# A change to a kernel

A Trainium2 kernel in raw Bass. Each change is traced through the code before it is run; then its result is given, and at the end why.

## The inputs

From the reference program:

~~~python
D_MODEL = 1024
BATCH = 1
SEQ = 256
DEPTH = 2
HEAD_DIM = 64
N_HEADS = 4
BRANCH_WIDTH = N_HEADS * HEAD_DIM
N_BRANCHES = 4
Q_BLOCK = 128
RMS_EPS = 1e-6
DSW_PATTERNS = ((128, 1), (512, 4), (2048, 16))
MLA_Q_RANK = 192
MLA_KV_RANK = 128
MLA_NOPE_DIM = 64
MLA_ROPE_DIM = 32
MLA_V_DIM = 64
ROPE_THETA = 10000.0
NSA_CMP_BLOCK = 32
NSA_CMP_STRIDE = 16
NSA_CMP_HIDDEN = 128
NSA_SEL_BLOCK = 64
NSA_TOP_N = 16
NSA_WINDOW = 512
NSA_KV_DIM = 64
NSA_FORCE_SCORE = 1e9
N_ALIBI_HEADS = 8
D_IN = sum(w for _, w in IN_SPLITS)
N_MIXERS = 2
N_ATTN_LAYERS = (DEPTH + 1) // 2
N_RWKV_LAYERS = DEPTH // 2
DA_HEADS = 8
DA_HEAD_DIM = D_MODEL // (2 * DA_HEADS)
DA_QBLOCK = 128
RMS_EPS_2 = 1e-5
RW_HEAD = 64
RW_HEADS = D_MODEL // RW_HEAD
RW_DECAY_LORA = max(32, int(round(1.8 * D_MODEL ** 0.5 / 32)) * 32)
RW_AAA_LORA = max(32, int(round(1.8 * D_MODEL ** 0.5 / 32)) * 32)
RW_MV_LORA = max(32, int(round(1.3 * D_MODEL ** 0.5 / 32)) * 32)
RW_GN_EPS = 64e-5
MOE_GROUPS = 4
def setup_inputs(seed=0):
    out = dict(first_inputs(seed))
    for name, value in second_inputs(seed + 1).items():
        if name != "x":
            out[name + "_2"] = value
    return out
def setup_inputs(seed=0):
    import zlib
    import numpy as np
    out = dict(_drawn_inputs(seed))
    spreads = {}
    factors = {'mla_q_norm': 7.563,
     'mla_kv_norm': 4.418,
     'nsa_b1': 8.0,
     'nsa_b2': 6.786,
     'b_merge': 8.0,
     'attn_subln_g_2': 6.259,
     'rw_w1_2': 8.0,
     'rw_w2_2': 8.0,
     'rw_a0_2': 5.66,
     'rw_k_k_2': 8.0,
     'rw_k_a_2': 7.034,
     'rw_lnx_g_2': 22.492,
     'rw_lnx_b_2': 24.318,
     'moe_rg_b_2': 8.0,
     'moe_re_b_2': 8.0}
    for name, (base, spread) in spreads.items():
        noise = np.random.default_rng([zlib.crc32(name.encode()), seed]).standard_normal(out[name].shape)
        drawn = base * np.exp(spread * noise) if base else spread * noise
        out[name] = __import__('jax').numpy.asarray(drawn.astype(out[name].dtype))
    for name, factor in factors.items():
        out[name] = (out[name] * factor).astype(out[name].dtype)
    return out
~~~

## The kernel

This version passes the check below. Parts that the changes do not touch are left out, as marked.

~~~python
import math
from contextlib import ExitStack
import numpy as np
import concourse.bass as bass
from concourse import mybir
F = mybir.dt.float32
ALU = mybir.AluOpType
ACT = mybir.ActivationFunctionType
AX = mybir.AxisListType.X
ADD, SUB, MUL, MAX, MIN = ALU.add, ALU.subtract, ALU.mult, ALU.max, ALU.min
P = 128
S = 256
D = 1024
NT = 2
KT = 8
# ... lines 16 to 22 left out
OWN = 5400
# ... lines 24 to 39 left out
        for tt in range(NT):
# ... lines 41 to 50 left out
    for tt in range(NT):
# ... lines 52 to 83 left out
class Done:
    def __init__(self, sem):
        self.sem, self.n, self.at, self.known = sem, 0, {}, False
# ... lines 87 to 99 left out
        self.at[name] = self.n
    def __call__(self, name):
        return self.sem, self.at[name] if self.known else 1
# ... lines 103 to 110 left out
    engine = None
# ... lines 112 to 142 left out
class Chunks:
    def __init__(self, sems):
        self.sems, self.at = sems, {}
    def landed(self, name):
        k, _, count = self.at.get(name, (0, None, 16))
        return self.sems[k], count
# ... lines 149 to 154 left out
def flat(a):
    return a.rearrange("p k s -> p (k s)")
# ... lines 157 to 164 left out
def wcols(ap, kt, w):
    return ap[:, 0:kt * w].rearrange("p (k n) -> p k n", k=kt)
def quarters(w):
    return [[w[:, 4 * k:4 * k + 4, 256 * n:256 * n + 256] for k in range(2)] for n in range(2)]
# ... lines 169 to 171 left out
def area(p, i):
    return p[:, 256 * i:256 * i + 256].rearrange("p (k s) -> p k s", k=2)
def memory(nc, T, out, ctx):
# ... lines 175 to 181 left out
    m.dve, m.act, m.pool, m.pe = Done(sem("dve_done")), Done(sem("act_done")), Done(sem("pool_done")), Done(sem("pe_done"))
    m.engines = (m.dve, m.act, m.pool, m.pe)
    m.ps = Slots([ctx.enter_context(nc.psum_tensor(f"ps{i}", [P, 1024], F))[:, :] for i in range(4)])
# ... lines 185 to 187 left out
    m.hsum = [m.extra[0][:, 512 * i:512 * i + 512].rearrange("p (k s) -> p k s", k=4) for i in range(4)]
# ... lines 189 to 196 left out
    m.hT = sb("hT", 2 * D).rearrange("p (k s) -> p k s", k=KT)
    m.mT = sb("mT", 2 * D).rearrange("p (k s) -> p k s", k=KT)
    m.small, m.small_at, m.small_next = sb("small", 256), {}, 0
    arena = m.arena = sb("arena", 21868)
    at = [0]
    def carve(w):
        a = arena[:, at[0]:at[0] + w]
        at[0] += w
        assert at[0] <= 21868, at[0]
        return a
# ... lines 207 to 240 left out
    m.tfirst = arena[:, 0:at[0]]
    m.Sb, m.Pb = ([carve(512), carve(1024)] for _ in range(2))
    m.PT = [carve(1024).rearrange("p (u n) -> p u n", u=4), carve(512).rearrange("p (u n) -> p u n", u=4)]
    m.PTn = flat(m.PT[0])[:, 0:S]
# ... lines 245 to 247 left out
    f.qT, f.kT = (carve(512).rearrange("p (j s) -> p j s", j=2) for _ in range(2))
    f.v = carve(512).rearrange("p (t n) -> p t n", t=NT)
    f.tmp = carve(1024)
    f.qTc = carve(512).rearrange("p (j s) -> p j s", j=2)
    b0 = at[0]
    carve(2048)
    z0 = at[0]
    f.zb = [carve(1024), carve(512)]
    f.sgates = [a.rearrange("p a b -> p (a b)") for a in (m.mT, m.hb, m.lnr)] + [arena[:, b0:b0 + 2048]]
    at[0] = z0
    f.cq = carve(704).rearrange("p (t n) -> p t n", t=NT)
    f.cT = carve(768).rearrange("p (k s) -> p k s", k=3)
    at[0] = z0
    f.blk, f.kcv = carve(1024).rearrange("p (q a n) -> p q a n", q=32, a=2), carve(256)
    at[0] = b0
    f.qk, f.rp = (carve(512).rearrange("p (u n) -> p u n", u=16) for _ in range(2))
    f.rT, f.ksd, f.kwd = carve(256), carve(256), carve(256)
    f.vs, f.vw = (carve(128).rearrange("p (t n) -> p t n", t=NT) for _ in range(2))
    at[0] = b0
    f.cg = carve(24).rearrange("p (t n) -> p t n", t=NT)
    f.hid = carve(64).rearrange("p (a n) -> p a n", a=2)
    f.kcd, f.vcb = carve(32), carve(256)
    f.sp, f.lg = [m.Sb[1], m.Sb[0]], [m.Pb[1], m.Pb[0]]
    at[0] = 0
    d = m.diff = Memory()
# ... lines 273 to 283 stand in the diff
    e.gates, e.sel, e.pos = (carve(64).rearrange("p (t n) -> p t n", t=NT) for _ in range(3))
    e.flag, e.flag2, e.flag3, e.few, e.less = (carve(16).bitcast(mybir.dt.int32) for _ in range(5))
    e.pad = carve(1)
    e.xe = [carve(1024) for _ in range(2)]
    e.ogT = [carve(512) for _ in range(2)]
    e.oh = carve(256)
    scratch = at[0]
# ... lines 291 to 302 left out
    assert at[0] <= OWN
    at[0] = OWN
    e.lent = [carve(SLOT) for _ in range(MORE)]
    at[0] = scratch
# ... lines 307 to 311 left out
    at[0] = 0
# ... lines 313 to 322 left out
    assert at[0] <= OWN
    at[0] = OWN
    r.kT = big()
    r.own = [arena[:, at[0] + 1024 * i:at[0] + 1024 * i + 1024] for i in range(2)]
# ... lines 327 to 329 left out
    r.own += [arena[:, at[0] + 1024 * i:at[0] + 1024 * i + 1024] for i in range(4)]
    r.xa, r.lw = (big() for _ in range(2))
    r.xb, r.xc = m.mT, m.hb.rearrange("p t d -> p (t d)").rearrange("p (k s) -> p k s", k=KT)
    r.bT, r.aa = r.aT, r.kk
    r.ra = arena[:, OWN + 4096:OWN + 8192].rearrange("p (t k s) -> p t k s", t=2, k=KT)
    r.rb_btok = [arena[:, o:o + 2048].rearrange("p (t x) -> p t x", t=2) for o in (OWN + 2048, OWN + 13312)]
    r.add = [flat(r.kT)[:, 1024 * i:1024 * i + 1024] for i in range(NT)]
    r.oT = r.Lc
    r.S = [None, r.st.rearrange("p k n -> p (k n)"), tab["cz1"][:, 0:512], tab["cz1"][:, 512:1024]]
    return m
def tensor_program(t, m):
    pe, act, dve, pool = m.pe, m.act, m.dve, m.pool
    tab, idn, hT, x = m.tab, m.idn, m.hT, m.x
    ps = m.ps
    ps.restart()
    def mm(lst, name=None):
        for n, (o, l, r, first, last) in enumerate(lst):
            i = t.matmul(o, l, r, start=first, stop=last, skip_group_check=True)
            if n == len(lst) - 1:
                i.then_inc(*pe.one(name))
# ... lines 350 to 352 left out
    def mm_to(lst, count, name):
        for n, (o, l, r, first, last) in enumerate(lst):
# ... lines 355 to 357 left out
    def tr(lst, name=None):
        for n, (o, a, e) in enumerate(lst):
# ... lines 360 to 362 left out
    def tile(name, *free):
        p, old = ps.take(name, *free)
        for engine, done in old:
            t.wait_ge(*engine(done))
        return p
# ... lines 368 to 376 left out
    def attn(T, score, vals, *ready):
        def scores():
            for i in (1, 0):
                p = tile(f"{T} score{i}", (dve, f"{T} sc{i}"))
                for engine, done in ready:
                    t.wait_ge(*engine(done))
                mm(score(p, i), f"{T} score{i}")
        def turned():
            for i in (1, 0):
                p = tile(f"{T} tr{i}", (act, f"{T} pt{i}"))
                p4 = m.Pb[i][:, 0:4 * P * (i + 1)].rearrange("p (u n) -> p u n", u=4)
                t.wait_ge(*dve(f"{T} pn{i}"))
                tr([(p[:, (u * (i + 1) + s) * P:(u * (i + 1) + s + 1) * P], p4[:, u, s * P:(s + 1) * P], idn)
                    for u in range(4) for s in range(i + 1)], f"{T} tr{i}")
        def values():
            p = tile(f"{T} pv", (dve, f"{T} o"))
            for i in (1, 0):
                t.wait_ge(*act(f"{T} pt{i}"))
            mm([(head(p, h)[:, s * P:S], vals(h, s), m.PT[s][:, HORD.index(h), :], s == 0, s == 1)
                for k in range(2) for s in range(2) for h in (2 * k, 2 * k + 1)], f"{T} pv")
        return scores, turned, values
# ... lines 398 to 402 left out
    def first_layer(l):
        f, L = m.first, f"l{l} "
        qT, kT, v, gates = f.qT, f.kT, f.v, []
# ... lines 406 to 408 left out
        def tok_major(name, wn, w, kw, c0, *free):
            p = tile(L + name, *free)
            o = p.rearrange("p (t n) -> p t n", t=NT)
            t.wait_ge(*m.w.landed(L + wn))
            mm(proj_tok(hT, wcols(m.w(L + wn), KT, kw), KT, [o[:, i, 0:w] for i in range(NT)], slice(c0, c0 + w)), L + name)
        def heads_T(name, wn, kw, c0, n, *free):
            p = tile(L + name, *free)
            t.wait_ge(*m.w.landed(L + wn))
            mm(proj_T(wcols(m.w(L + wn), KT, kw), hT, KT,
                      [(p[:, i * 256:(i + 1) * 256], slice(c0 + i * P, c0 + (i + 1) * P)) for i in range(2 * n)]), L + name)
        def fill(n=2):
            for _ in range(n):
# ... lines 421 to 426 left out
                def part(i, a, b, n):
                    mm([(p[:, 256 * i + P * c:256 * i + P * c + P], a[:, k, P * c:P * c + P], b[:, k, :], k == 0, k == 3)
                        for c in range(2) for k in range(4)], f"{name} p{n}")
                if g % 2 == 0:
                    p = tile(name, (act, name + " p1"), (dve, name + " out"))
                    t.wait_ge(*m.w.landed(wn))
                    part(0, a11, b11, 1)
                    t.wait_ge(*pool(L + "hsum"))
                    t.wait_ge(*pool(name + " s2"))
                    part(1, s2, h2, 6)
                    part(2, a21, h3, 7)
                    t.wait_ge(*pool(name + " s1"))
                    part(3, s1, h1, 5)
                else:
# ... lines 441 to 443 left out
                    t.wait_ge(*pool(L + f"gate{g - 1} s4"))
                    part(3, s2, b22, 3)
        def score_qk(q, k):
            def go(p, i):
                SL = P * (i + 1)
                return [(p[:, hh * 512 + j * SL:hh * 512 + (j + 1) * SL], q[64 * hh:64 * hh + 64, j, i * P:(i + 1) * P],
                         k(hh, j)[:, 0:SL], True, True) for j in range(2) for hh in range(2)]
            return go
        def gate_T(name, wn, kw, c0):
            p = tile(L + name, (dve, L + name))
            t.wait_ge(*m.w.landed(L + wn))
            mm(proj_T(wcols(m.w(L + wn), KT, kw), hT, KT, [(p[:, 512 * n:512 * n + 256], slice(c0 + n * P, c0 + n * P + P)) for n in range(2)]),
               L + name)
        def merge(b):
            wn = L + f"branch{b}"
            w = wcols(m.w(wn), 2, D)
            for half in range(2):
                name = L + f"merge{b}{half}"
                p = tile(name, (dve, name + " out"))
                t.wait_ge(*m.w.landed(wn))
# ... lines 464 to 471 left out
        pv = tile(L + "a v", (dve, L + "a gate"))
# ... lines 473 to 484 left out
        t.wait_ge(*m.w.landed(L + "in1"))
# ... lines 486 to 491 left out
        t.wait_ge(*m.w.landed(L + "in2"))
        mm(lc[:KT], L + "b c0")
# ... lines 494 to 499 left out
        heads_T("a qk", "in0", 512, 0, 2, (act, L + "a kT"))
# ... lines 501 to 503 left out
        scores, turned, values = attn(L + "a", score_qk(qT, lambda hh, j: kT[64 * hh:64 * hh + 64, j]), place(v),
                                      (act, L + "a kT"), (dve, L + "a v"))
        scores()
        fill(1)
        gate_T("b gate", "in3", 512, 0)
        turned()
        fill(1)
        values()
        p = tile(L + "b cT", (dve, L + "b cT"))
        t.wait_ge(*dve(L + "b cq normed"))
        tr([(p[0:w, k * 256 + i * P:k * 256 + i * P + P], f.cq[:, i, o_:o_ + w], idn)
            for k, (o_, w) in enumerate(((0, 128), (128, 64), (192, 128))) for i in range(NT)], L + "b cT")
        heads_T("c q", "in3", 512, 256, 1, (act, L + "c qT"))
        w_uq, w_ukv, cT = m.w_uq[l], m.w_ukv[l], f.cT
        p = tile(L + "b qk", (act, L + "b kT"))
        t.wait_ge(*dve(L + "b cT"))
        mm([(p[:, j * 256:(j + 1) * 256], w_uq[:, 0, j * P:(j + 1) * P], cT[:, 0, :], j == 0, False) for j in range(2)]
           + [(p[:, 512 + j * 256:768 + j * 256], w_ukv[:, j * P:(j + 1) * P], cT[:, 2, :], True, True) for j in range(2)]
           + [(p[:, j * 256:(j + 1) * 256], w_uq[0:64, 1, j * P:(j + 1) * P], cT[0:64, 1, :], False, True) for j in range(2)], L + "b qk")
# ... lines 523 to 534 left out
        def score_b(p, i):
            SL, tk = P * (i + 1), slice(i * P, (i + 1) * P)
            hs = [(j, hh, slice(64 * hh, 64 * hh + 64), p[:, hh * 512 + j * SL:hh * 512 + (j + 1) * SL]) for j in range(2) for hh in range(2)]
            return ([(o, qT[r, j, tk], kT[r, j, 0:SL], j == 0, False) for j, hh, r, o in hs]
                    + [(o, f.rT[r, tk], krm[r, j, 0:SL], False, True) for j, hh, r, o in hs])
        wv = wcols(m.w(L + "in4"), KT, 396)
        p = tile(L + "c k", (act, L + "c kw"))
        t.wait_ge(*m.w.landed(L + "in4"))
        lst = [(p[:, 512 * n:512 * n + 256], wv[:, k, P * n:P * n + P], hT[:, k, :], k == 0, k == 7) for n in range(2) for k in range(KT)]
        mm(lst, L + "c k")
        scores, turned_b, values_b = attn(L + "b", score_b, place(v), (act, L + "b kT"), (dve, L + "b krm"))
        scores()
        p = tile(L + "c v", (act, L + "c g"))
        mm(proj_tok(hT, wv, KT, [p[:, i * 512:i * 512 + 140] for i in range(NT)], slice(256, 396)), L + "c v")
        fill(1)
        turned_b()
        scores, turned, values = attn(L + "s", score_qk(f.qTc, lambda hh, j: f.ksd[64 * hh:64 * hh + 64, :]), lambda h, s: f.vs[:, s, :],
                                      (act, L + "c qT"), (act, L + "c kw"), (dve, L + "c vw"))
        scores()
# ... lines 554 to 556 left out
        t.wait_ge(*m.w.landed(L + "nsa1"))
# ... lines 558 to 565 left out
        turned()
        fill(1)
        values()
        p = tile(L + "c kc", (dve, L + "c vc"))
        t.wait_ge(*dve(L + "c hid"))
        lst = [(p[64 * hh:64 * hh + 64, 0:32], m.w2n[l][:, 0, :], f.hid[:, 0, :], True, True) for hh in range(2)]
# ... lines 572 to 574 left out
        for i in (1, 0):
            tk = slice(i * P, (i + 1) * P)
            p = tile(L + f"n score{i}", (dve, L + f"n sc{i}"))
            t.wait_ge(*dve(L + "c vc"))
# ... lines 579 to 596 stand in the diff
        for s in range(2):
            w = S - s * P
            p = tile(L + f"d z{s}", (dve, L + f"d z{s}"))
            t.wait_ge(*act(L + "d kT"))
            mm([(p[:, hh * 512 + j * w:hh * 512 + (j + 1) * w], kT[64 * hh:64 * hh + 64, j, s * P:(s + 1) * P],
                 qT[64 * hh:64 * hh + 64, j, s * P:S], True, True) for j in range(2) for hh in range(2)], L + f"d z{s}")
# ... lines 603 to 606 left out
        p2 = tile(L + "d sum1", (dve, L + "d s1"))
# ... lines 608 to 614 left out
        mm([(p2[:, 0:512], tab["upp"], sp[1], True, True)], L + "d sum1")
        fill(1)
        merge(0)
        p = tile(L + "d pv", (dve, L + "y3"))
        t.wait_ge(*dve(L + "d a"))
        t.wait_ge(*dve(L + "d v"))
        mm([(head(p, h)[:, s * P:S], v[:, s, h * 64:(h + 1) * 64], f.lg[s].rearrange("p (u n) -> p u n", u=4)[:, HORD.index(h), :],
             s == 0, s == 1) for k in range(2) for s in range(2) for h in (2 * k, 2 * k + 1)], L + "d pv")
# ... lines 623 to 627 left out
        for i in range(NT):
            p = tile(L + f"out{i}", (dve, L + f"x{i}"))
            ws = [wcols(m.w(L + f"wout{half}"), KT, 512) for half in range(2)]
            for half in range(2):
                t.wait_ge(*m.w.landed(L + f"wout{half}"))
            for part in range(2):
                t.wait_ge(*dve(L + f"merged{part}"))
                lst = [(p[:, 512 * half:512 * half + 512], m.mT[:, k, i * P:(i + 1) * P], ws[half][:, k, :], k == 0, k == KT - 1)
                       for half in range(2) for k in range(4 * part, 4 * part + 4)]
                mm(lst, L + f"out{i}" if part else None)
                if i and not part:
# ... lines 639 to 646 left out
    def product(n, srcT, i, ks, *ready, halves=range(2)):
        name = f"{n} out{i}"
        if ks[0] == 0 and halves[0] == 0:
            tile(name, (dve, f"{n} ln{i}"))
            ps.held.add(ps.of[name])
            for half in range(2):
                t.wait_ge(*m.w.landed(f"{n} wo{half}"))
# ... lines 654 to 656 left out
        for half in halves:
            mm([(p[:, 512 * half:512 * half + 512], srcT[:, k, i * P:(i + 1) * P], wcols(m.w(f"{n} wo{half}"), KT, 512)[:, k, :],
                 k == 0, k == KT - 1) for k in ks], name + ("", "a")[half == 0] if ks[-1] == KT - 1 else None)
    def join(n, l, tiles):
        pe.name(f"{n} end")
        for i in tiles:
# ... lines 663 to 670 left out
            for half in range(2):
                t.wait_ge(*(second(name + " out b") if half else act(name + " out a")))
                mm([(p[:, 0:36], hT[:, k, i * P:(i + 1) * P], m.rw36[:, 36 * (KT * l + k):36 * (KT * l + k + 1)], k == 0, k == KT - 1)
                    for k in range(4 * half, 4 * half + 4)], f"moe{l} route{i}" if half else None)
            done, turned = ps(name)[:, 0:512], hT[:, 0:4, tiles[0] * P:(tiles[0] + 1) * P]
            mm([(done, idn, turned, True, True) for _ in range(2 if i == tiles[0] else 4)], f"{n} idle{i}")
    def diff_attention():
        d = m.diff
        units = [(g, i) for g in range(4) for i in (1, 0)]
        def opened(n, first, last, *free):
            if first:
                tile(n, *free)
                ps.held.add(ps.of[n])
                t.wait_ge(*m.w.landed(n))
            if last:
                ps.held.discard(ps.of[n])
            return ps(n)
        def proj_qk(name, half, *cs):
            n = f"da {name}{half}"
# ... lines 690 to 695 stand in the diff
            p = opened(n, i == 0 and ks[0] == 0, done, (act, n))
            t.wait_ge(*act(f"fn{i} out a"))
            t.wait_ge(*dve(f"fn{i} out b"))
            mm([(p[:, i * 512:(i + 1) * 512], hT[:, k, i * P:(i + 1) * P], wcols(m.w(n), KT, 512)[:, k, :], k == 0, k == KT - 1)
                for k in ks], n if done else None)
# ... lines 701 to 708 stand in the diff
            n = f"da{g}{i} "
            a = (d.Sb, d.S2)[g % 2][i][:, 0:2 * P * (i + 1)]
            p = tile(n + "tr", (act, n + "pt"))
            t.wait_ge(*dve(n + "a"))
            tr([(p[:, c * P:(c + 1) * P], a[:, c * P:(c + 1) * P], idn) for c in range(2 * (i + 1))], n + "tr")
        def values(g, i):
            n = f"da{g}{i} "
            p = tile(n + "pv", (act, n + "o"))
# ... lines 717 to 723 left out
            mm(lst, n + "pv")
# ... lines 725 to 728 left out
            tr([(p[:, (k // 2 * 4 + k % 2) * P:(k // 2 * 4 + k % 2 + 1) * P], d.o[:, i, (4 * half + k) * P:(4 * half + k + 1) * P], idn)
                for k in range(4)], name)
        def out(i, half, halves=range(2)):
            product("da", d.oT, i, range(4 * half, 4 * half + 4), act(f"da oT{i}{half} out a"), dve(f"da oT{i}{half} out b"), halves=halves)
# ... lines 733 to 740 stand in the diff
        proj_qk("q", 1, 2, 3)
        turned(*units[0])
        score(*units[2])
        proj_qk("k", 1, 0)
        values(*units[0])
        turned(*units[1])
        proj_qk("k", 1, 1)
        values(*units[1])
        score(*units[3])
        proj_qk("k", 1, 2)
        turned(*units[2])
        proj_qk("k", 1, 3)
        ps.late.add(ps.of["da k1"])
        values(*units[2])
        turned(*units[3])
        score(*units[4])
        proj_v(1, 0, range(4))
        values(*units[3])
# ... lines 759 to 761 left out
        turned(*units[4])
# ... lines 763 to 767 left out
        turned(*units[5])
        out(1, 0, (0,))
        values(*units[4])
        values(*units[5])
        turned(*units[6])
        out(1, 0, (1,))
        values(*units[6])
        turned(*units[7])
        out(0, 0, (0,))
        values(*units[7])
# ... lines 778 to 783 left out
    def moe(l):
# ... lines 785 to 801 left out
        def rest_of_first():
            for n, (o, a, b, first, last) in enumerate(gathered(psum[0][:, 512:1024], range(4, 8))):
# ... lines 804 to 807 left out
            for n, (o, a, b) in enumerate(gates_T(psum[1][:, 0:512])):
# ... lines 809 to 817 left out
        def first_round(pr, q):
            gv = wcols(m.w(M + f"{pr} gu{q}"), 2, 2 * D)
# ... lines 820 to 824 left out
            t.wait_ge(*m.w.landed(M + f"{pr} gu{q}"))
# ... lines 826 to 834 left out
        def several(pr, before, R):
# ... lines 836 to 863 left out
            dst = (psum[0][:, 512:1024], psum[1][:, 0:512], psum[1][:, 512:1024])
            def turned(r, g):
# ... lines 866 to 882 left out
            for q in range(2):
                t.wait_ge(*m.w.landed(wd[q]))
# ... lines 885 to 908 left out
        def any_number(pr, before):
# ... lines 910 to 915 left out
            for w in wg:
                t.wait_ge(*m.w.landed(w))
# ... lines 918 to 928 left out
            for w in wd:
                t.wait_ge(*m.w.landed(w))
            t.wait_ge(*dve(N + "f hid1"))
            for a in range(2):
                h3 = e.hid[a].rearrange("p (k s) -> p k s", k=4)
# ... lines 934 to 946 left out
        def up_to_cap(pr, before):
# ... lines 948 to 959 left out
            for q in range(2):
                t.wait_ge(*m.w.landed(wd[q]))
# ... lines 962 to 1024 left out
        ps.free = [((dve, M + "experts"), (act, M + "experts"))] * 2 + [((dve, M + "end"), (act, M + "experts"))] * 2
# ... lines 1026 to 1032 left out
    def rwkv():
# ... lines 1034 to 1042 left out
        def proj(name, ready, src, halves=range(2)):
            for half in halves:
                n = f"rw {name}{half}"
                p = tile(n, (act, n))
                t.wait_ge(*m.w.landed(n))
# ... lines 1048 to 1050 left out
        t.wait_ge(*m.w.landed("rw k0"))
# ... lines 1052 to 1061 left out
        t.wait_ge(*m.w.landed("rw lora1"))
        t.wait_ge(*dve("rw mix3"))
        t.wait_ge(*dve("rw mix4"))
        mm([o for k in range(KT) for o in ((p[0:64, 0:256], lv[:, k, 0:64], r.xb[:, k, :], k == 0, k == 7),
                                           (p[64:128, 512:768], lv[:, k, 64:128], r.xc[:, k, :], k == 0, k == 7))], "rw wa")
        for half in range(2):
# ... lines 1068 to 1070 left out
            t.wait_ge(*m.w.landed("rw lora2"))
# ... lines 1072 to 1104 left out
        def values(half):
# ... lines 1106 to 1108 left out
            t.wait_ge(*m.w.landed(n))
# ... lines 1110 to 1140 left out
        def turned(i, n):
# ... lines 1142 to 1284 left out
def vector_program(v, m):
    pe, act, dve, pool = m.pe, m.act, m.dve, m.pool
    tab, x, ps, sml, vcol, rrow = m.tab, m.x, m.ps, m.sml, m.vcol, m.rrow
# ... lines 1288 to 1290 left out
    def tt(o, a, b, op, name=None):
        after_own()
        v.tensor_tensor(o, a, b, op).then_inc(*dve.one(name))
    def ts(o, a, s1, s2, op0, op1, name=None):
        after_own()
        if op1 is None:
            v.tensor_scalar(o, a, s1, None, op0).then_inc(*dve.one(name))
        else:
            v.tensor_scalar(o, a, s1, s2, op0, op1).then_inc(*dve.one(name))
# ... lines 1300 to 1308 left out
    def cp(o, a, name=None):
        after_own()
        v.tensor_copy(o, a).then_inc(*dve.one(name))
# ... lines 1312 to 1316 left out
        for half in range(2):
# ... lines 1318 to 1342 left out
    def scores(n, T, p, Sb, SL, scale, bias, guard):
        s_ = Sb[:, 0:4 * SL]
        v.wait_ge(*pe(T + " score" + n))
        stt(s_.rearrange("p (a n) -> p a n", a=2), two(p, 2 * SL), scale, bias.rearrange("p (a n) -> p a n", a=2), MUL, ADD,
            f"{T} sc{n}")
        mx = sml(f"{T} mx{n}", 4)
        red(mx, s_.rearrange("p (u n) -> p u n", u=4), MAX)
        ts(mx, mx, -1.0, 1e29 if guard else None, MUL, MIN if guard else None, f"{T} mx{n}")
# ... lines 1351 to 1357 left out
    def normed(n, T, SL, guard, gated=None):
# ... lines 1359 to 1361 left out
        p4 = m.Pb[int(n)][:, 0:4 * SL].rearrange("p (u n) -> p u n", u=4)
        tt(p4, p4, bc(ri.unsqueeze(2), [P, 4, SL]), MUL, f"{T} pn{n}")
    def attn(T, was, scale, bias, into):
        def scored():
            for i in (1, 0):
                if was:
                    v.wait_ge(*act(f"{was} exp{i}"))
                scores(str(i), T, ps(f"{T} score{i}"), m.Sb[i], P * (i + 1), scale, bias(i), False)
        def summed(gated=None):
            for i in (1, 0):
                normed(str(i), T, P * (i + 1), False, gated and gated(i))
        def outputs():
            v.wait_ge(*pe(f"{T} pv"))
            into(ps(f"{T} pv")[:, 0:512].rearrange("p (k s) -> p k s", k=2), f"{T} o")
        return scored, summed, outputs
    def first_layer(l):
        f, L = m.first, f"l{l} "
# ... lines 1379 to 1401 left out
        def fill(n=1):
            for _ in range(n):
# ... lines 1404 to 1407 left out
                if g % 2 == 0:
                    v.wait_ge(*act(name + " p1"))
                    tt(c12, c11, area(p, 1), ADD)
                    v.wait_ge(*pe(name + " p5"))
# ... lines 1412 to 1414 left out
                else:
                    v.wait_ge(*pe(name + " p2"))
                    tt(c11, c11, area(p, 0), ADD)
                    v.wait_ge(*pe(name + " p3"))
# ... lines 1419 to 1426 left out
        cq, cT, qk, rp = f.cq, f.cT, f.qk, f.rp
# ... lines 1428 to 1535 left out
        v.wait_ge(*pe(L + "n pv"))
# ... lines 1537 to 1546 left out
        for s in range(2):
# ... lines 1548 to 1550 left out
            tt(zb[s], zb[s], sp[s], SUB)
# ... lines 1552 to 1558 left out
        tt(zb[0], zb[0], ps(L + "d sum0"), SUB, L + "d s0")
        v.wait_ge(*pe(L + "d sum1"))
        tt(zb[1], zb[1], ps(L + "d sum1")[:, 0:512], SUB, L + "d s1")
# ... lines 1562 to 1568 left out
        v.wait_ge(*pe(L + "d pv"))
        tt(f.yT[3], ps(L + "d pv")[:, 0:512].rearrange("p (k s) -> p k s", k=2), gate[1], MUL, L + "y3")
# ... lines 1571 to 1575 left out
    def final_norm(i):
        n = f"fn{i}"
        ss = sml(n, 1)
        v.wait_ge(*pe(f"l1 out{i}"))
        tt(x[:, i, :], x[:, i, :], ps(f"l1 out{i}"), ADD, f"l1 x{i}")
# ... lines 1581 to 1587 left out
        cp(m.hT[:, 4:8, i * P:(i + 1) * P], ps(n)[:, 512:1024].rearrange("p (k s) -> p k s", k=4), n + " out b")
    def layer_norm(n, product, rows, i, name):
# ... lines 1590 to 1596 left out
        def normed():
# ... lines 1598 to 1603 left out
            for half in range(2):
                c = slice(512 * half, 512 * half + 512)
                stt(x[:, i, c], x[:, i, c], mv[:, 0:1], m.lnr[:, 0, c], SUB, MUL)
                stt(x[:, i, c], x[:, i, c], mv[:, 1:2], m.lnr[:, 1, c], MUL, ADD, name + ("a", "")[half])
        return added, normed
    def join(n, l, rows, tiles):
# ... lines 1610 to 1620 left out
        cp(m.hT[:, 4:8, second * P:(second + 1) * P], ps(f"{n} xT{second}")[:, 512:1024].rearrange("p (k s) -> p k s", k=4), f"{n} xT{second} out b")
        route(l, tiles)
    def oT_out(n, dst, i):
        v.wait_ge(*pe(f"{n} oT{i}"))
        cp(dst[:, 4:8, i * P:(i + 1) * P], ps(f"{n} oT{i}")[:, 512:1024].rearrange("p (k s) -> p k s", k=4), f"{n} oT{i} out b")
    def diff_attention():
        d = m.diff
# ... lines 1628 to 1631 left out
            tt(d.tmp[:, 0:64], rrow("lam", 64, 128 * n), rrow("lam", 64, 128 * n + 64), MUL)
            red(lam[:, n:n + 1], d.tmp[:, 0:64], ADD, "da lam" if n else None)
        v.wait_ge(*act("da lam"))
        tt(lam[:, 2:3], lam[:, 1:2], lam[:, 0:1], SUB)
# ... lines 1636 to 1641 stand in the diff
                v.wait_ge(*pe(f"da{g - 2}{i} tr"))
            scores("", n, ps(f"da{g}{i} score"), (d.Sb, d.S2)[g % 2][i], P * (i + 1), 0.125, tab[f"cz{i}"], False)
        def back(g, i):
            n, SL = f"da{g}{i}", P * (i + 1)
# ... lines 1646 to 1653 left out
        def squares(i, half):
            o4, h4, ss = heads(i, half, d.o), heads(i, half, m.hb), sml(f"da o{i}{half}", 4)
            v.wait_ge(*act(f"da{2 * half + 1}{i} o"))
            tt(h4, o4, o4, MUL)
            red(ss, h4, ADD)
# ... lines 1659 to 1662 left out
            rec(ss, ss)
            tt(o4, o4, bc(ss.unsqueeze(2), [P, 4, 128]), MUL, f"da o{i}{half} normed")
        def oT_half(i, half):
            n = f"da oT{i}{half}"
# ... lines 1667 to 1672 stand in the diff
        squares(1, 0)
        front(*units[4])
        normed(1, 0)
        squares(0, 0)
# ... lines 1677 to 1691 left out
    def route(l, tiles):
# ... lines 1693 to 1696 left out
        def first_of(dst, val, eq, rising, n, top, op):
# ... lines 1698 to 1700 left out
            tt(dst, eq, each(e.ix, n), op)
# ... lines 1702 to 1713 left out
    def gate_in(l):
        e, M = m.moe, f"moe{l} "
        tt(e.ex[:, :, 0:4], e.lo[:, :, 0:4], bc(e.mx.unsqueeze(2), [P, 2, 4]), SUB)
        tt(e.m2, e.m2, e.m1, SUB, M + "gates in")
# ... lines 1718 to 1892 left out
        for half in range(2):
# ... lines 1894 to 1898 left out
    def rwkv():
        r = m.rw
        hT, xx, kT, kk, aT, Lc, lw, rT = m.hT, r.xx, r.kT, r.kk, r.aT, r.Lc, r.lw, r.rT
# ... lines 1902 to 1961 left out
        def masked(dst, src, key, name=None):
# ... lines 1963 to 2014 left out
        def norm(i, half, parts=(0, 1)):
            cols, heads = slice(512 * half, 512 * half + 512), slice(8 * half, 8 * half + 8)
# ... lines 2017 to 2068 left out
        for half in range(2):
# ... lines 2070 to 2077 left out
def scalar_program(s, m):
    pe, act, dve = m.pe, m.act, m.dve
    T, tab, x, ps, sml, vcol = m.T, m.tab, m.x, m.ps, m.sml, m.vcol
# ... lines 2081 to 2083 left out
    def fn(o, a, f, name=None, bias=None, scale=1.0, acc=None):
# ... lines 2085 to 2091 left out
    def cp(o, a, name=None):
        after_own()
        s.activation(o, a, ACT.Copy).then_inc(*act.one(name))
# ... lines 2095 to 2119 left out
    def first_layer(l):
        f, L, gates = m.first, f"l{l} ", []
        tmp = f.tmp
        def sigmoid_of(n, done, c0=0, t0=0):
# ... lines 2124 to 2127 left out
        def fill(n=2):
            for _ in range(n):
# ... lines 2130 to 2132 left out
                c11 = gate_quarters(f, g // 2)[0][0]
                if g % 2 == 0:
                    s.wait_ge(*pe(n_ + " p6"))
# ... lines 2136 to 2151 left out
        def turned(T):
            for i in (1, 0):
                s.wait_ge(*pe(f"{T} tr{i}"))
                p4 = ps(f"{T} tr{i}")[:, 0:512 * (i + 1)].rearrange("p (u s n) -> p u s n", u=4, s=i + 1)
                for k in range(i + 1):
                    dst = m.PT[k] if k else m.PT[0][:, :, i * P:(i + 1) * P]
# ... lines 2158 to 2177 left out
        s.wait_ge(*pe(L + "b qk"))
# ... lines 2179 to 2185 left out
        for half in range(2):
# ... lines 2187 to 2189 left out
        s.wait_ge(*dve(L + "c vw"))
# ... lines 2191 to 2204 left out
        heads_out("d q", ((f.qT, "d qT"),))
# ... lines 2206 to 2209 left out
        heads_out("d k", ((f.kT, "d kT"),))
        s.wait_ge(*pe(L + "n pv"))
        turned(L + "w")
# ... lines 2213 to 2221 left out
        s.wait_ge(*dve(L + "d s1"))
# ... lines 2223 to 2226 left out
    def final_norm(i):
        n, ss = f"fn{i}", sml(f"fn{i}", 1)
        s.wait_ge(*dve(f"l1 x{i}"))
# ... lines 2230 to 2232 left out
        tile_out(n, m.hT, i)
# ... lines 2234 to 2237 left out
    def join(n, tiles):
        act.name(f"{n} end")
        for i in tiles:
            layer_norm(f"{n}{i}")
            s.wait_ge(*pe(f"{n} xT{i}a"))
            cp(m.hT[:, 0:4, i * P:(i + 1) * P], ps(f"{n} xT{i}")[:, 0:512].rearrange("p (k s) -> p k s", k=4), f"{n} xT{i} out a")
            if i == tiles[0]:
                s.wait_ge(*pe(f"{n} xT{i}"))
                cp(m.hT[:, 4:8, i * P:(i + 1) * P], ps(f"{n} xT{i}")[:, 512:1024].rearrange("p (k s) -> p k s", k=4), f"{n} xT{i} out b")
    def rows(i):
        s.dma_start(m.lnr, T["lrows"][i]).then_inc(m.rows_landed, 16)
    def diff_attention():
        d, lam = m.diff, sml("da lam", 4)
        s.wait_ge(*dve("l1 merged1"))
# ... lines 2252 to 2259 left out
        def qk_out(name, dst, half):
            n = f"da {name}{half}"
            s.wait_ge(*pe(n))
            cp(dst[:, 4 * half:4 * half + 4, :], ps(n).rearrange("p (h s) -> p h s", h=4), n)
# ... lines 2264 to 2271 left out
        def turned(g, i):
# ... lines 2273 to 2275 left out
        def values(g, i):
            n = f"da{g}{i} "
            s.wait_ge(*pe(n + "pv"))
            cp(d.o[:, i, 2 * g * P:(2 * g + 2) * P], ps(n + "pv")[:, 0:256], n + "o")
# ... lines 2280 to 2282 left out
            fn(ss, ss, ACT.Sqrt, f"da o{i}{half} rms")
        def oT_half(i, half):
            n = f"da oT{i}{half}"
            s.wait_ge(*pe(n))
# ... lines 2287 to 2294 stand in the diff
        turned(*units[0])
        front(*units[2])
        values(*units[0])
        turned(*units[1])
        values(*units[1])
        front(*units[3])
        turned(*units[2])
        qk_out("k", d.kT, 1)
        values(*units[2])
        turned(*units[3])
        rms(1, 0)
        values(*units[3])
# ... lines 2307 to 2309 left out
        turned(*units[4])
# ... lines 2311 to 2314 left out
        turned(*units[5])
        oT_half(0, 0)
        front(*units[7])
        values(*units[4])
        values(*units[5])
        turned(*units[6])
        values(*units[6])
        turned(*units[7])
        rms(1, 1)
        values(*units[7])
# ... lines 2325 to 2328 left out
    def moe(l):
# ... lines 2330 to 2343 left out
        def several(pr, before, R):
# ... lines 2345 to 2356 left out
            for r, sg in enumerate((e.sg, *e.sg2)[:R]):
# ... lines 2358 to 2371 left out
        for quarter, buf in enumerate((psum[0][:, 0:256], psum[1][:, 512:768])):
# ... lines 2373 to 2428 left out
    def rwkv():
        r = m.rw
        B = blocks(m)
        for half in range(2):
            p4 = ps(f"rw in{half}").rearrange("p (k s) -> p k s", k=4)
# ... lines 2434 to 2448 left out
        for half in range(2):
# ... lines 2450 to 2475 left out
        for half in range(2):
# ... lines 2477 to 2479 left out
        def out(i, n, dst, mark=" out"):
# ... lines 2481 to 2524 left out
        for i, half in ((0, 0), (0, 1), (1, 0), (1, 1)):
# ... lines 2526 to 2531 left out
    fn(sml("tiny", 1)[0:1], m.mT[0:1, 0, 0:1], ACT.Sqrt)
# ... lines 2533 to 2542 left out
def gpsimd_program(g, m):
    pe, act, dve, pool = m.pe, m.act, m.dve, m.pool
    def both(o, a, b, op, name=None):
        g.wait_ge(*pool.all())
        g.tensor_tensor(o, a, b, op).then_inc(*pool.one(name))
    g.memset(m.mT[:, 0:2, :], 0.0).then_inc(*pool.one("zeros"))
    g.wait_ge(m.consts_landed, 32)
    for l in range(L1):
        L = f"l{l} "
        (b11, b12), (b21, b22) = [[m.hT[:, 4 * k:4 * k + 4, P * i:P * i + P] for i in range(NT)] for k in range(2)]
        (h1, h2, h3, h4), (s1, s2) = m.hsum, m.wsum
# ... lines 2554 to 2556 left out
        if l:
            g.wait_ge(*pe("l0 gate15 p3"))
        both(h3, b22, b12, SUB)
        both(h1, b12, b11, SUB)
        both(h2, b22, h1, SUB)
        both(h4, b21, h2, SUB, L + "hsum")
        for c in range(8):
            wn, name, was = L + f"merge{c}", L + f"gate{2 * c}", L + f"gate{2 * c - 1}"
            (a11, a12), (a21, a22) = quarters(wcols(m.w(wn), KT, 512))
            g.wait_ge(*m.w.landed(wn))
            both(a21, a11, a21, SUB)
            if c == 2:
                g.wait_ge(*pe(L + "b rv"))
                g.wait_ge(*dve(L + "b rope"))
                g.memset(m.first.blk.rearrange("p q a n -> p (q a n)"), 0.0).then_inc(*pool.one(L + "blk zero"))
            if c:
                g.wait_ge(*pe(was + " p3"))
            both(s2, a22, a21, SUB, name + " s2")
# ... lines 2575 to 2580 stand in the diff
        g.wait_ge(*pe(n + " end"))
        g.wait_ge(*act(n + " end"))
        g.wait_ge(*dve(n + " end"))
        g.memset(m.moe.acc, 0.0).then_inc(*pool.one(M + "acc zero"))
# ... lines 2585 to 2602 left out
def sync_program(y, m):
# ... lines 2604 to 2614 left out
    def landing(k, name):
        m.w.at[name] = (k, ring[k], 16 * count[k])
    def cols(name, ap, c0, w, freed, kt=KT):
        k = slot(name, freed)
        count[k] += 1
        y.dma_start(ring[k][:, 0:kt * w], ap[:, kt * c0:kt * (c0 + w)]).then_inc(m.w.sems[k], 16)
        landing(k, name)
    def pieces(name, freed, *parts):
        k = slot(name, freed)
        for dst, src in parts:
            count[k] += 1
            y.dma_start(dst(ring[k]), src).then_inc(m.w.sems[k], 16)
        landing(k, name)
    def first_tables():
        n = 0
        for dst, src in ((m.row, T["rows"]), (m.tfirst, T["tfirst"]), (m.tab["cz0"], T["cz0"]), (m.tab["cz1"], T["cz1"]),
                         (m.rw36, T["wr"])):
            y.dma_start(dst, src).then_inc(m.first_landed, 16)
# ... lines 2633 to 2636 left out
    for l in range(L1):
        L, win = f"l{l} ", T["w_in"][l]
        gate = [0]
        def merge_gate(n=1):
            for _ in range(n):
                g = gate[0]
                gate[0] += 1
                cols(L + f"merge{g}", T["w_merge"][l, g // 2], 512 * (g % 2), 512, L + f"gate{2 * g + 1} p3")
        def branch(b):
            cols(L + f"branch{b}", T["w_branch"][l, b], 0, D, L + f"merge{b}1", 2)
# ... lines 2647 to 2652 left out
        else:
            cols(L + "in1", win, 512, 512, L + "a v")
        cols(L + "in2", win, 1024, 352, L + "b c")
        cols(L + "in0", win, 0, 512, L + "a qk")
# ... lines 2657 to 2659 left out
        cols(L + "in3", win, 1376, 512, L + "c q")
        merge_gate()
        cols(L + "in4", win, 1888, 396, L + "c v")
# ... lines 2663 to 2666 left out
        cols(L + "in5", win, 2284, 512, L + "c gate")
        cols(L + "in6", win, 2796, 512, L + "d v")
        cols(L + "in7", win, 3308, 256, L + "d gate")
# ... lines 2670 to 2673 left out
        branch(2)
        merge_gate(2)
        branch(3)
        for half in range(2):
# ... lines 2678 to 2684 stand in the diff
        if l == 0:
            free[RING + MORE] = ((pe, "l1 gate15 p3"),)
        M = f"moe{l} "
        for k in range(MORE):
# ... lines 2689 to 2692 left out
        for pr in range(E // 2):
            N = M + f"{pr} "
            for q in range(4):
                cols(N + f"gu{q}", T["moe_w_gu_2"][l, pr], 2 * D * q, 2 * D, N + f"gu{q}", 2)
            for q in range(2):
                cols(N + f"dn{q}", T["moe_w_down_2"][l, pr], 2 * D * q, 2 * D, N + f"dn{q}", 2)
        order[:] = [k for k in order if k < RING]
    over = ((pe, "da30 pv"), (act, "da30 pt"), (dve, "da30 a"))
    experts(0, (over,) * MORE)
    wr = T["rw_w_rkv_2"][0]
    for half in range(2):
        cols(f"rw k{half}", wr[1], 512 * half, 512, f"rw k{half}")
    cols("rw lora1", T["lora1"], 0, 288, "rw g")
    pieces("rw lora2", "rw gt1", (lambda s: s[:, 0:1024], T["lora2"]), (lambda s: s[:, 1024:2048], T["rw_g2_2"][0, 0:128]),
           *[((lambda j: lambda s: s[32 * j:32 * j + 32, 2048:3072])(j), T["rw_g2_2"][0, 128:160]) for j in range(4)])
    for half in range(2):
        cols(f"rw r{half}", wr[0], 512 * half, 512, f"rw r{half}")
    for half in range(2):
        cols(f"rw v{half}", wr[2], 512 * half, 512, f"rw v{half}")
# ... lines 2712 to 2716 left out
    cols("rw wo0", T["rw_w_o_2"][0], 0, 512, "rw out1")
    k = slot("rw wo1", "rw out1")
    for q, step in enumerate(("rw0 K", "rw0 mv", "rw1 K", "rw1 mv")):
# ... lines 2720 to 2731 left out
        for _ in range(2):
# ... lines 2733 to 2838 left out
~~~

## The check

Each version is built for the chip and then run in the instruction-level simulator with its race detector on. The run must end, and the outputs must be finite and agree with the reference within bounds. A version can fail by a data race, a semaphore race, a deadlock, NaN or inf, wrong values, a read of memory that it has not written, or a refusal by the build. The simulator fills memory that was never written with NaN and refuses most reads of bytes that still belong to an earlier tile.

## Change 1, to the kernel above

~~~diff
--- before.py
+++ after.py
@@ -273,11 +273,16 @@
     d.oT = carve(2048).rearrange("p (k s) -> p k s", k=KT)
     d.o = carve(2048).rearrange("p (t n) -> p t n", t=NT)
     d.tmp, d.lneg, d.sub = carve(256), carve(1), carve(1)
+    assert at[0] <= OWN - 1024
     at[0] = OWN
     d.qT, d.kT = (carve(2048).rearrange("p (h s) -> p h s", h=8) for _ in range(2))
     d.v = carve(2048).rearrange("p (t n) -> p t n", t=NT)
     d.Sb, d.Pb, d.PTb = ([carve(512), carve(1024)] for _ in range(3))
     d.S2, d.P2 = ([carve(512), carve(1024)] for _ in range(2))
+    d.hsum = [flat(m.mT)[:, 512 * i:512 * i + 512].rearrange("p (k s) -> p k s", k=4) for i in range(4)]
+    d.s2 = [carve(1024).rearrange("p (k n) -> p k n", k=4) for _ in range(2)]
+    at[0] = OWN - 1024
+    d.s1 = carve(1024).rearrange("p (k n) -> p k n", k=4)
     at[0] = 0
     e = m.moe = Memory()
     e.acc = m.mT.rearrange("p k s -> p (k s)").rearrange("p (t d) -> p t d", t=NT)
@@ -579,18 +584,18 @@
             mm([(p[:, hh * 512 + j * 32:hh * 512 + j * 32 + 32], f.qTc[64 * hh:64 * hh + 64, j, tk],
                  f.kcd[64 * hh:64 * hh + 64, :], True, True) for j in range(2) for hh in range(2)], L + f"n score{i}")
         heads_T("d q", "in5", 512, 256, 1, (act, L + "d qT"))
-        scores, turned, values = attn(L + "w", score_qk(f.qTc, lambda hh, j: f.kwd[64 * hh:64 * hh + 64, :]), lambda h, s: f.vw[:, s, :],
-                                      (act, L + "c qT"), (dve, L + "c vw"))
-        scores()
         for i in (1, 0):
             p = tile(L + f"n tr{i}", (act, L + f"n pt{i}"))
             t.wait_ge(*dve(L + f"n pn{i}"))
             tr([(p[:, 0:P], m.Pb[i][:, 0:P], idn)], L + f"n tr{i}")
-        heads_T("d k", "in6", 512, 0, 1, (act, L + "d kT"))
+        scores, turned, values = attn(L + "w", score_qk(f.qTc, lambda hh, j: f.kwd[64 * hh:64 * hh + 64, :]), lambda h, s: f.vw[:, s, :],
+                                      (act, L + "c qT"), (dve, L + "c vw"))
+        scores()
         p = tile(L + "n pv", (dve, L + "n o"))
         for i in (1, 0):
             t.wait_ge(*act(L + f"n pt{i}"))
         mm([(p[:, S * k:S * k + S], f.vcb[:, k * P:k * P + P], m.PTn, True, True) for k in range(2)], L + "n pv")
+        heads_T("d k", "in6", 512, 0, 1, (act, L + "d kT"))
         turned()
         tok_major("d v", "in6", 256, 512, 256, (dve, L + "d v"))
         values()
@@ -690,6 +695,28 @@
             p = opened(n, cs[0] == 0, cs[-1] == 3, (act, n))
             mm(proj_T(wcols(m.w(n), KT, 512), hT, KT, [(p[:, c * 256:(c + 1) * 256], slice(c * P, (c + 1) * P)) for c in cs]),
                n if cs[-1] == 3 else None)
+        def seven(name, c):
+            n = f"da {name}0"
+            (a11, a12), (a21, a22) = quarters(wcols(m.w(n), KT, 512))
+            (b11, b12), (b21, b22) = [[hT[:, 4 * k:4 * k + 4, P * i:P * i + P] for i in range(NT)] for k in range(2)]
+            (h1, h2, h3, h4), s1, s2 = d.hsum, d.s1, d.s2[c]
+            def part(p, i, a, b, which):
+                mm([(p[:, 256 * i + P * e:256 * i + P * e + P], a[:, k, P * e:P * e + P], b[:, k, :], k == 0, k == 3)
+                    for e in range(2) for k in range(4)], f"{n} p{which}")
+            p = tile(n + " a", (act, n + " p1"), (dve, n + " half"))
+            t.wait_ge(*m.w.landed(n))
+            part(p, 0, a11, b11, 1)
+            t.wait_ge(*pool("da hsum"))
+            t.wait_ge(*pool(n + " s2"))
+            part(p, 1, s2, h2, 6)
+            part(p, 2, a21, h3, 7)
+            t.wait_ge(*pool(n + " s1"))
+            part(p, 3, s1, h1, 5)
+            p = tile(n + " b", (dve, n + " out"))
+            part(p, 0, a12, b21, 2)
+            part(p, 1, a22, h4, 4)
+            t.wait_ge(*pool(n + " s4"))
+            part(p, 2, s2, b22, 3)
         def proj_v(half, i, ks=range(KT)):
             n = f"da v{half}"
             done = i == 1 and ks[-1] == KT - 1
@@ -701,8 +728,11 @@
         def score(g, i):
             SL, n = P * (i + 1), f"da{g}{i} score"
             p = tile(n, (dve, f"da{g}{i} sc"))
-            t.wait_ge(*act(f"da q{g // 2}"))
-            t.wait_ge(*act(f"da k{g // 2}"))
+            for name in "qk":
+                if g < 2:
+                    t.wait_ge(*dve(f"da {name}0 out"))
+                else:
+                    t.wait_ge(*act(f"da {name}1"))
             mm([(p[:, cc * 512 + hl * SL:cc * 512 + (hl + 1) * SL], d.qT[64 * cc:64 * cc + 64, 2 * g + hl, i * P:(i + 1) * P],
                  d.kT[64 * cc:64 * cc + 64, 2 * g + hl, 0:SL], True, True) for hl in range(2) for cc in range(2)], n)
         def turned(g, i):
@@ -733,8 +763,8 @@
         proj_v(0, 0)
         final_norm(1)
         proj_v(0, 1)
-        for name in "qk":
-            proj_qk(name, 0, *range(4))
+        for c, name in enumerate("qk"):
+            seven(name, c)
         score(*units[0])
         proj_qk("q", 1, 0, 1)
         score(*units[1])
@@ -1636,6 +1666,22 @@
         ts(d.lneg, lam[:, 2:3], 0.2, None, SUB, None)
         ts(d.sub, vcol("subln"), 0.8, None, MUL, None, "da sub")
         units = [(g, i) for g in range(4) for i in (1, 0)]
+        def seven(name):
+            n, dst = f"da {name}0", (d.qT, d.kT)[name == "k"]
+            p = ps(n + " a")
+            (c11, c12), (c21, c22) = [[dst[:, 2 * j:2 * j + 2, P * i:P * i + P] for i in range(NT)] for j in range(2)]
+            v.wait_ge(*act(n + " p1"))
+            tt(c12, c11, area(p, 1), ADD)
+            v.wait_ge(*pe(n + " p5"))
+            tt(c21, c12, area(p, 2), ADD)
+            tt(c22, c21, area(p, 3), ADD)
+            tt(c12, c12, area(p, 3), ADD, n + " half")
+            p = ps(n + " b")
+            v.wait_ge(*pe(n + " p4"))
+            tt(c11, c11, area(p, 0), ADD)
+            tt(c21, c21, area(p, 1), ADD)
+            v.wait_ge(*pe(n + " p3"))
+            tt(c12, c12, area(p, 2), ADD, n + " out")
         def front(g, i):
             n = f"da{g}{i}"
             if g > 1:
@@ -1667,6 +1713,8 @@
             v.wait_ge(*pe(n))
             ts(d.oT[:, 4 * half + 2:4 * half + 4, i * P:(i + 1) * P], ps(n)[:, 512:768].rearrange("p (k s) -> p k s", k=2), d.sub, None,
                MUL, None, n + " out b")
+        for name in "qk":
+            seven(name)
         for n in range(4):
             front(*units[n])
             back(*units[n])
@@ -2287,8 +2335,10 @@
             fn(d.oT[:, 4 * half:4 * half + 2, i * P:(i + 1) * P], ps(n)[:, 0:256].rearrange("p (k s) -> p k s", k=2), ACT.Copy,
                n + " out a", scale=d.sub)
         v_out(0)
-        qk_out("q", d.qT, 0)
-        qk_out("k", d.kT, 0)
+        for name, dst in (("q", d.qT), ("k", d.kT)):
+            n = f"da {name}0"
+            s.wait_ge(*pe(n + " p6"))
+            cp(dst[:, 0:2, 0:P], area(ps(n + " a"), 0), n + " p1")
         front(*units[0])
         front(*units[1])
         qk_out("q", d.qT, 1)
@@ -2575,6 +2625,32 @@
             both(s1, a11, s2, ADD, name + " s1")
             g.wait_ge(*pe(name + " p6"))
             both(s2, a12, s2, SUB, name + " s4")
+    d = m.diff
+    (b11, b12), (b21, b22) = [[m.hT[:, 4 * k:4 * k + 4, P * i:P * i + P] for i in range(NT)] for k in range(2)]
+    (h1, h2, h3, h4), s1 = d.hsum, d.s1
+    for c, name in enumerate("qk"):
+        n, s2 = f"da {name}0", d.s2[c]
+        (a11, a12), (a21, a22) = quarters(wcols(m.w(n), KT, 512))
+        g.wait_ge(*m.w.landed(n))
+        both(a21, a11, a21, SUB)
+        if c == 0:
+            g.wait_ge(*dve("l1 merged1"))
+            g.wait_ge(*pe("l1 d pv"))
+        both(s2, a22, a21, SUB, n + " s2")
+        if c:
+            g.wait_ge(*pe("da q0 p5"))
+        both(s1, a11, s2, ADD, n + " s1")
+        if c == 0:
+            g.wait_ge(*pe("l1 out1"))
+            for i in range(NT):
+                g.wait_ge(*act(f"fn{i} out a"))
+                g.wait_ge(*dve(f"fn{i} out b"))
+            both(h3, b22, b12, SUB)
+            both(h1, b12, b11, SUB)
+            both(h2, b22, h1, SUB)
+            both(h4, b21, h2, SUB, "da hsum")
+        g.wait_ge(*pe(n + " p6"))
+        both(s2, a12, s2, SUB, n + " s4")
     for l in range(2):
         M = f"moe{l} "
         n = "da" if l == 0 else "rw"
@@ -2678,7 +2754,7 @@
             cols(L + f"wout{half}", T["w_out"][l], 512 * half, 512, L + "out1")
     wq = T["attn_w_qkv_2"][0]
     for name, c0 in (("v0", 2048), ("q0", 0), ("k0", 1024), ("q1", 512), ("k1", 1536), ("v1", 2560)):
-        cols("da " + name, wq, c0, 512, "da " + name)
+        cols("da " + name, wq, c0, 512, "da " + name + (" p3" if name in ("q0", "k0") else ""))
     for half in range(2):
         cols(f"da wo{half}", T["attn_w_o_2"][0], 512 * half, 512, "da out0")
     def experts(l, ready, late=()):
~~~

### Trace

1. Hunks in order.
 - Memory: asserts space below `OWN - 1024`; adds `d.hsum` over `m.mT`, two `d.s2` after `d.P2`, and `d.s1` at arena 4376 to 5400.
 - PE, first layer: `n tr` moves ahead of the `w` scores; `d k` moves behind `n pv`.
 - PE, diff attention: `seven` replaces `proj_qk` for q0 and k0, with two PSUM tiles each. `score` waits on new names for g < 2.
 - DVE: a `seven` combiner runs before the first `front`.
 - ACT: copies area 0 as `p1` in place of `qk_out` for half 0.
 - Pool: forms the operand sums.
 - SP: q0 and k0 weight slots are freed by `p3`.

2. Space. `oT` 2048 + `o` 2048 + 256 + 1 + 1 = 4354 words, and the assert allows 5400 - 1024 = 4376. Above `OWN`: q and k 4096, v 2048, three pairs 4608, two pairs 3072, so 5400 + 13824 = 19224. The two `s2` buffers end at 21272, below 21868. `d.s1` ends at exactly 5400, where `d.qT` starts. The four hsums take 4 × 512 = 2048 words, the width of `mT`. All fit.

3. Algebra. `quarters` yields a[n][k], and the b blocks are b[k][i]. Pool writes a21 := a11 - a21, then s2 = a22 - a21', which is a21 + a22 - a11. Then s1 = a11 + s2 = a21 + a22, and s4 = a12 - s2. Also h1 = b12 - b11, h2 = b22 - h1, h3 = b22 - b12, h4 = b21 - h2.
 DVE: c12 = P1 + P6; c21 = c12 + P7; c22 = c21 + P5; c12 += P5. Later c11 += P2, c21 += P4 and c12 += P3. P4 uses h4, the negative of the usual t4, so adding is right. All four blocks match Winograd's form.

4. Layout. `part` writes `256*i + P*e`, and `area` reads that as [2, 128]. Column block e of quarter n is head 2n + e, and the destination is `dst[:, 2*j:2*j+2, P*i...]`. For n = 1, e = 1 this is head 3, the old `c = 3`. Each tile of this kind fits within 1024 fp32, and a 128-column matmul stays in one bank.

5. PSUM banks. Do readers meet the PE in a bank? Tile a holds areas 0 and 1 in one 2 KiB bank, and 2 and 3 in the next. ACT waits `p6`, the last write to the first bank, then reads area 0 while PE writes the second. DVE reads area 1 after `act p1`, and areas 2 and 3 after `p5`. Tile b: DVE waits `p4` and reads areas 0 and 1 while `p3` goes to the second bank, and area 2 is read after `p3`. The PSUM page's bank and quadrant rule is kept. The accumulation groups run one after another, so a later `start` clears bits only of finished groups. Closed.

6. Tile release. Tile a is released by `act p1` and `dve half`; `half` marks DVE's last read of it, area 3. Tile b is released by `out`, also the last read. Do the four tiles block one another? DVE needs only ACT `p1` and the PE marks of the same projection. ACT runs `v_out(0)`, whose input precedes `seven` on PE, then q `p1` and k `p1`. No tile of k is needed to free a tile of q. The inner rule of `Slots.take` is left out.

7. Pool against PE. For q, Pool does a21, s2, s1 and hsum, then waits q `p6` and makes s4. PE does p1, waits hsum and s2, does p6 and p7, waits s1, does p5, p2 and p4, waits s4, does p3. No cycle. For k, `s2` is the other buffer, and `s1` is rewritten after `g.wait_ge(*pe("da q0 p5"))`, its only PE reader. `s2` becomes s4 only after `p6`. The hsums are written once and serve both projections. `both` waits `pool.all()`, which covers the warning that consecutive Pool instructions are not a barrier across Q7 cores.

8. Are the weight slots safe? The in-place a21 write follows `landed`. PE's p1 reads n = 0, k = 0, while a21 is n = 1, k = 0, so the bytes are disjoint. p7 reads a21 after the s2 wait, a later Pool count. The refill waits `p3`, issued after all PE reads and after PE waited for s4, Pool's last read. Matmuls complete in program order, as the Trainium skill's TensorE page states. Closed.

9. Reused bytes. `hsum` overlies `mT`, which PE's final projection reads. Pool waits `pe("l1 out1")` and both `fn{i} out a` and `out b` before the first hsum write. Those waits also cover any scratch the final norm might use and the writes of `hT`. The next `mT` user, the `acc` memset, is later on Pool and follows `pe(n + " end")`, so PE's hsum reads have ended. Pool's reads of `hT` precede hsum, which PE waits for, long before `xT` permits a rewrite.
 `s1` and `s2` overlay the first layer. Pool waits `dve("l1 merged1")` and `pe("l1 d pv")` first. The merged mark follows the branch merges, hence the readers of `yT` and the gates. The exact tail of `f` there is partly left out.
 Expert loads may reach the `s2` bytes. They wait `da30 pv`, behind k `p3` on PE, and PE had waited for Pool's s4. Closed.

10. Readers of q and k. For units 0 to 3, g < 2 and `score` waits `da q0 out` and `da k0 out`. `out` is the last DVE write, and DVE had waited on ACT's `p1` write of c11. For g ≥ 2 the waits are `act da q1` and `da k1`, still produced by `qk_out`. PE's first part reads `hT` with no wait of its own, but `proj_v(0, 0)` and `proj_v(0, 1)` waited for both norms earlier on PE.

11. First-layer reorder. Can `n tr`, now ahead of the `w` scores, wait on something that needs those scores? It waits `dve(n pn{i})` and a slot. If DVE did `w` scoring before `n pn`, there would be a cycle; DVE lines 1428 to 1535 are left out, so this stays open. ACT side: `d k` is copied out, then `s.wait_ge(*pe(L + "n pv"))`. PE now issues `n pv` before `d k`. It needs `n pt`, and whether ACT puts that before its wait for `d k` is left to lines 2191 to 2209. Since `n pv` gates the ACT stream right after `d k`, `n pt` must lie before that wait in the passing kernel, at the latest around the `d k` copy. The copy's own line is followed at once by the `n pv` wait, so `n pt` precedes the copy. No cycle there. PTn is overwritten by `turned(w)` only after `n pv`, as before.

12. Weighing. The printed arithmetic, banks, buffers and semaphores of the seven-product path all close. The sums stay in fp32, in the form the merge gates already use, so rounding should be small. The riskiest new access is Pool's hsum write into `mT`, closed by `g.wait_ge(*pe("l1 out1"))`. The remaining risk is a deadlock from the `n tr` reorder or slot rotation in unseen lines; no printed line shows one. The forecast is a pass.

Verdict before the run: it passes the check (chance of passing: 77 in 100).

### Result

The version passed the check. It also gave the right result on a Trainium2 chip.

## Why change 1 passed

A near version failed with a data race:

~~~text
PsumBankConflict: PSUM bank conflict (core 0): DVE READ(ps0) and the earlier PE WRITE(ps0) both use PSUM bank 1, partitions 0-31, and nothing orders them: the earlier instruction is PE instruction #2141 and engine DVE is only synchronized with PE instructions through #2133.
Prior Instruction I-8221 :  PE Matmult out=[dt.float32@ps0_set+896:[[1024, 128], [1, 128]]] in=[dt.float32@hT_set+1920:[[2048, 128], [1, 128]], dt.float32@arena_set+20120:[[21868, 128], [1, 128]]] start_tensor_calc=False stop_tensor_calc=True tile_size=(128, 128) tile_position=(0, 0)  update:S[pe_done]++1
[cut]
~~~

From that version to this one:

~~~diff
--- before.py
+++ after.py
@@ -715,7 +715,7 @@
             p = tile(n + " b", (dve, n + " out"))
             part(p, 0, a12, b21, 2)
-            part(p, 2, a22, h4, 4)
+            part(p, 1, a22, h4, 4)
             t.wait_ge(*pool(n + " s4"))
-            part(p, 3, s2, b22, 3)
+            part(p, 2, s2, b22, 3)
         def proj_v(half, i, ks=range(KT)):
             n = f"da v{half}"
@@ -1678,10 +1678,9 @@
             tt(c12, c12, area(p, 3), ADD, n + " half")
             p = ps(n + " b")
-            v.wait_ge(*pe(n + " p2"))
+            v.wait_ge(*pe(n + " p4"))
             tt(c11, c11, area(p, 0), ADD)
-            v.wait_ge(*pe(n + " p4"))
-            tt(c21, c21, area(p, 2), ADD)
+            tt(c21, c21, area(p, 1), ADD)
             v.wait_ge(*pe(n + " p3"))
-            tt(c12, c12, area(p, 3), ADD, n + " out")
+            tt(c12, c12, area(p, 2), ADD, n + " out")
         def front(g, i):
             n = f"da{g}{i}"
~~~

The easiest place to break is tile `b`, where DVE combines products while PE still writes the last one. The deciding rule, from the Trainium skill's PSUM page and the message, is that two engines may not be in one bank and quadrant at once, even at different columns.

A bank holds 512 fp32, so areas 0 and 1 share bank 0 of the tile and areas 2 and 3 share bank 1. The near version put p4 in area 2 and p3 in area 3. DVE, having waited only for `" p4"`, read `area(p, 2)` while p3 was written.

The message fits. Offset 896 is 768 + 128, the second column block of area 3. `hT` offset 1920 is k = 7, token block 1, part of `b22`. Arena offset 20120 is 19224 + 896, inside the first `d.s2`. So this is the last matmul of q0's p3; #2141 is eight past #2133, the eight matmuls of one `part`. The DVE read is likely that of area 2.

Here `part(p, 1, a22, h4, 4)` keeps p2 and p4 in bank 0, and `v.wait_ge(*pe(n + " p4"))` precedes both reads there. Product p3 goes alone to bank 1 by `part(p, 2, s2, b22, 3)`, and DVE reads it after `" p3"`. In tile `a`, the waits for `act p1` (itself after p6) and for p5 give the same separation.

The trace in hindsight. The forecast was right. Step 5 decided it: it placed p2 and p4 in one bank of tile `b`, p3 in the other, and matched each DVE read to its wait. The recount agrees: 19224 and 21272 words for the carves, the sign of `h4`, and the slot and `s1` handovers.

Step 12 called the write into `mT` the riskiest access; the near run shows the bank split of tile `b` was the place that broke. Steps 6, 9 and 11 left slot rotation, the first layer's tail and the `n tr` reorder to left-out lines. The passing check settles these for the simulated run: no deadlock and no race was met. The chip run gave the right result as well.

To carry over. When several products share a PSUM tile and another engine reads some before the last is written, work out each area's 2 KiB bank and check that the wait before a read covers every write to that bank that does not itself wait for the read, not only the area read.
